# A change to a kernel

A Trainium2 kernel in Tile for eight cores. Each change is traced through the code before it is run; then its result is given, and at the end why.

## The inputs

From the reference program:

~~~python
D_MODEL = 2048
BATCH = 1
SEQ = 256
DEPTH = 2
MIX_WIDTH = D_MODEL
HEAD_DIM = 128
Q_BLOCK = 128
SB_WIDTH = MIX_WIDTH // 2
SB_HEADS = SB_WIDTH // HEAD_DIM
SC_WIDTH = MIX_WIDTH - SB_WIDTH
SC_GROUPS = SC_WIDTH // HEAD_DIM
CONV_WIDTH = 3
CHUNK = 128
SG_WIDTH = MIX_WIDTH // 2
SG_GROUP_DIM = 128
SG_GROUPS = SG_WIDTH // SG_GROUP_DIM
FOX_WIDTH = MIX_WIDTH - SG_WIDTH
FOX_HEADS = FOX_WIDTH // HEAD_DIM
IN_AB = 3 * SB_WIDTH + 3 * SC_WIDTH
IN_CD = 2 * SG_WIDTH + 3 * FOX_WIDTH + FOX_HEADS
D_FF = 5632
EPS = 1e-6
kernel_name = "hybrid_stickbreak_shortconv_chunkgmlp_fox_block"
_drawn_inputs = setup_float32
def setup_float32(seed: int = 0) -> dict:
    key = jax.random.key(0)
    ks = iter(jax.random.split(key, 32))
    f32 = jnp.float32
    def w(shape, fan_in):
        return jax.random.normal(next(ks), shape, f32) * (fan_in ** -0.5)
    def gain(n):
        return 1.0 + 0.02 * jax.random.normal(next(ks), (n,), f32)
    inp = {}
    inp["x"] = jax.random.normal(next(ks), (BATCH, SEQ, D_MODEL), f32)
    inp["l0_mix_norm_g"] = gain(D_MODEL)
    inp["l0_w_in"] = w((D_MODEL, IN_AB), D_MODEL)
    inp["l0_sc_conv_w"] = w((CONV_WIDTH, SC_WIDTH), CONV_WIDTH)
    inp["l0_w_out"] = w((MIX_WIDTH, D_MODEL), MIX_WIDTH)
    inp["l0_ffn_norm_g"] = gain(D_MODEL)
    inp["l0_ffn_up"] = w((D_MODEL, 2 * D_FF), D_MODEL)
    inp["l0_ffn_conv_w"] = w((CONV_WIDTH, 2 * D_FF), CONV_WIDTH)
    inp["l0_ffn_down"] = w((D_FF, D_MODEL), D_FF)
    inp["l1_mix_norm_g"] = gain(D_MODEL)
    inp["l1_w_in"] = w((D_MODEL, IN_CD), D_MODEL)
    inp["l1_fox_b_f"] = 1.0 + 0.5 * jax.random.normal(next(ks), (FOX_HEADS,), f32)
    inp["l1_sg_w"] = w((SG_GROUPS, CHUNK, CHUNK), CHUNK)
    inp["l1_sg_b"] = 1.0 + 0.1 * jax.random.normal(next(ks), (SG_GROUPS, CHUNK), f32)
    inp["l1_sg_norm_g"] = gain(SG_WIDTH)
    inp["l1_w_out"] = w((MIX_WIDTH, D_MODEL), MIX_WIDTH)
    inp["l1_ffn_norm_g"] = gain(D_MODEL)
    inp["l1_ffn_up"] = w((D_MODEL, 2 * D_FF), D_MODEL)
    inp["l1_ffn_conv_w"] = w((CONV_WIDTH, 2 * D_FF), CONV_WIDTH)
    inp["l1_ffn_down"] = w((D_FF, D_MODEL), D_FF)
    inp["final_norm_g"] = gain(D_MODEL)
    return inp
def setup_float32(seed=0):
    import zlib
    import numpy as np
    out = dict(_drawn_inputs(seed))
    spreads = {}
    factors = {'l0_ffn_norm_g': 4.036,
     'l1_mix_norm_g': 4.796,
     'l1_sg_norm_g': 72.167,
     'l1_ffn_norm_g': 23.494,
     'final_norm_g': 23.655,
     'l1_sg_b': 2.948,
     'l1_fox_b_f': 2.993}
    for name, (base, spread) in spreads.items():
        noise = np.random.default_rng([zlib.crc32(name.encode()), seed]).standard_normal(out[name].shape)
        drawn = base * np.exp(spread * noise) if base else spread * noise
        out[name] = __import__('jax').numpy.asarray(drawn.astype(out[name].dtype))
    for name, factor in factors.items():
        out[name] = (out[name] * factor).astype(out[name].dtype)
    return out
def setup_inputs():
    return {k: jnp.asarray(v).astype(jnp.bfloat16) for k, v in setup_float32(0).items()}
~~~

## The kernel

This version passes the check below.

~~~python
import concourse.bass as bass
from concourse import mybir
BF = mybir.dt.bfloat16
F32 = mybir.dt.float32
ALU = mybir.AluOpType
ACTF = mybir.ActivationFunctionType
AX = mybir.AxisListType
RG = [list(range(8))]
CORES = ("core_a", "core_b", "hbm")
P = 128
D = 2048
EPS = 1e-6
SCALE = 128 ** -0.5
NEG = -1e30
def input_shard_spec():
    return {
        "l0_sc_conv_w": (None, CORES),
        "l0_w_out": (None, CORES),
        "l0_ffn_norm_g": (CORES,),
        "l0_ffn_down": (CORES, None),
        "l1_mix_norm_g": (CORES,),
        "l1_fox_b_f": (CORES,),
        "l1_sg_w": (CORES, None, None),
        "l1_sg_b": (CORES, None),
        "l1_sg_norm_g": (CORES,),
        "l1_w_out": (None, CORES),
        "l1_ffn_norm_g": (CORES,),
        "l1_ffn_down": (CORES, None),
        "final_norm_g": (CORES,),
    }
def kernel(tc, ins, outs):
    nc = tc.nc
    from contextlib import ExitStack
    with ExitStack() as es:
        _body(tc, nc, ins, outs, es)
def _body(tc, nc, ins, outs, es):
    const = es.enter_context(tc.sbuf_pool(name="const", bufs=1))
    wp = es.enter_context(tc.sbuf_pool(name="wp", bufs=1))
    rp = es.enter_context(tc.sbuf_pool(name="rp", bufs=1))
    ap_ = es.enter_context(tc.sbuf_pool(name="ap", bufs=1))
    tp = es.enter_context(tc.sbuf_pool(name="tp", bufs=2))
    pp = es.enter_context(tc.psum_pool(name="pp", bufs=8))
    es.enter_context(tc.manual_schedule(engines={mybir.EngineType.SP}))
    mm = nc.tensor.matmul
    V = nc.vector
    A = nc.scalar
    def bank(dt=F32):
        return pp.tile([P, 512 if dt == F32 else 1024], dt, name="bank", tag="bank")
    x = ins["x"]
    pid = nc.sync.partition_id()
    xin = []
    for h in range(2):
        t = wp.tile([P, D], BF, name=f"xin{h}", tag=f"xin{h}")
        A.dma_start(out=t[:], in_=x[0, h * P:(h + 1) * P, :])
        xin.append(t)
    xown = ap_.tile([P, 2, 256], BF, name="xown")
    nc.sync.dma_start(out=xown[:], in_=x[0, :, bass.ds(pid * 256, 256)].rearrange("(h p) n -> p h n", p=P))
    prm = const.tile([32, P], BF, name="prm")
    def prow(r, n, src):
        A.dma_start(out=prm[r:r + n, :], in_=src)
    V.memset(prm[:], 0.0)
    prow(0, 16, ins["l0_mix_norm_g"].rearrange("(k p) -> k p", p=P))
    prow(16, 3, ins["l0_sc_conv_w"][:, :])
    prow(19, 2, ins["l0_ffn_norm_g"].rearrange("(k p) -> k p", p=P))
    prow(21, 2, ins["l1_mix_norm_g"].rearrange("(k p) -> k p", p=P))
    prow(23, 2, ins["l1_ffn_norm_g"].rearrange("(k p) -> k p", p=P))
    prow(25, 2, ins["final_norm_g"].rearrange("(k p) -> k p", p=P))
    prow(27, 1, ins["l1_sg_norm_g"].rearrange("(k p) -> k p", p=P))
    wd_hist = []
    def wload(out, in_, free=False):
        d = nc.sync.dma_start(out=out, in_=in_)
        if not free and len(wd_hist) >= 2:
            tc.add_manual_dep(d.ins, wd_hist[-2].ins.name,
                              mybir.DependencyInfo(mybir.DependencyClass.Sync, mybir.DependencyReason.DATA),
                              reason="bounded prefetch")
        if not free:
            wd_hist.append(d)
        return d
    def load_in0():
        tiles = []
        for g in range(4):
            t = wp.tile([P, 4, 6, P], BF, name=f"win0{g}", tag=f"win{g}")
            for b in range(6):
                src = ins["l0_w_in"][g * 512:(g + 1) * 512, bass.ds(pid * P + b * 1024, P)]
                wload(t[:, :, b, :], src.rearrange("(k p) n -> p k n", p=P), free=True)
            tiles.append(t)
        return tiles
    def load_in1():
        tiles = []
        order = (0, 2, 3, 1, 4)
        with nc.allow_non_contiguous_dma(reason="one forget-gate column"):
            for g in range(4):
                t = wp.tile([P, 4, 648], BF, name=f"win1{g}", tag=f"win{g}")
                for j, b in enumerate(order):
                    src = ins["l1_w_in"][g * 512:(g + 1) * 512, bass.ds(pid * P + b * 1024, P)]
                    wload(t[:, :, j * P:(j + 1) * P], src.rearrange("(k p) n -> p k n", p=P))
                src = ins["l1_w_in"][g * 512:(g + 1) * 512, bass.ds(pid + 5120, 1)]
                wload(t[:, :, 640:641], src.rearrange("(k p) n -> p k n", p=P))
                tiles.append(t)
        return tiles
    def load_out(l):
        t = wp.tile([P, 16, 256], BF, name=f"wo{l}", tag=f"wo{l}")
        for k in range(2):
            wload(t[:, 8 * k:8 * k + 8, :],
                  ins[f"l{l}_w_out"][1024 * k:1024 * (k + 1), :].rearrange("(k p) n -> p k n", p=P))
        return t
    def load_up(l):
        res = {}
        w = ins[f"l{l}_ffn_up"]
        for name, off, base, n in (("g1", 0, 0, 384), ("u1", 5632, 0, 384), ("g2", 0, 384, 320), ("u2", 5632, 384, 320)):
            t = wp.tile([P, 16, n], BF, name=f"up{l}{name}", tag=f"up{name}")
            for k in range(2):
                src = w[1024 * k:1024 * (k + 1), bass.ds(pid * 704 + off + base, n)]
                wload(t[:, 8 * k:8 * k + 8, :], src.rearrange("(k p) n -> p k n", p=P))
            res[name] = t
        t = wp.tile([P, 16, P], BF, name=f"up{l}t", tag="upt")
        V.tensor_copy(out=t[:, :, 0:64], in_=res["g2"][:, :, 256:320])
        V.tensor_copy(out=t[:, :, 64:128], in_=res["u2"][:, :, 256:320])
        res["t"] = t
        return res
    def load_down(l):
        t = wp.tile([P, 6, D], BF, name=f"wd{l}", tag="wd")
        w = ins[f"l{l}_ffn_down"]
        for k in range(0, 5, 2):
            n = 2 if k < 4 else 1
            wload(t[:, k:k + n, :], w[k * P:(k + n) * P, :].rearrange("(k p) n -> p k n", p=P))
        wload(t[0:64, 5, :], w[640:704, :])
        return t
    win0 = load_in0()
    G = nc.gpsimd
    def cmask(name, init, fill, op, cm, pat, dt=F32):
        t = const.tile([P, P], dt, name=name)
        G.memset(t[:], init)
        G.affine_select(out=t[:], in_=t[:], compare_op=op, fill=fill, base=0,
                        pattern=[[pat, P]], channel_multiplier=cm)
        return t
    identb = cmask("identb", 0.0, 1.0, ALU.not_equal, 1, -1, BF)
    identf = cmask("identf", 0.0, 1.0, ALU.not_equal, 1, -1)
    negk = cmask("negk", 0.0, NEG, ALU.is_gt, -1, 1, BF)
    negq = cmask("negq", 0.0, NEG, ALU.is_ge, 1, -1, BF)
    tinc = cmask("tinc", -1.0, 0.0, ALU.is_ge, 1, -1)
    tgt = cmask("tgt", 1.0, 0.0, ALU.is_gt, 1, -1)
    tle = cmask("tle", -1.0, 0.0, ALU.is_ge, -1, 1)
    wmask = cmask("wmask", 1.0, 0.0, ALU.is_ge, -1, 1)
    nones = const.tile([P, P], F32, name="nones")
    V.memset(nones[:], -1.0)
    ones1 = const.tile([P, 1], F32, name="ones1")
    V.memset(ones1[:], 1.0)
    mhalf = const.tile([P, 1], F32, name="mhalf")
    V.memset(mhalf[:], -0.5)
    pb = bank(BF)
    nc.tensor.transpose(pb[:, 0:32], prm[:], identb[0:32, 0:32])
    prmT = const.tile([P, 32], F32, name="prmT")
    V.tensor_copy(out=prmT[:], in_=pb[:, 0:32])
    gL0 = lambda kb: prmT[:, kb:kb + 1]
    scw = lambda j: prmT[:, 16 + j:17 + j]
    gown = {("ffn", 0): 19, ("mix", 1): 21, ("ffn", 1): 23, ("fin", 0): 25}
    sgg = prmT[:, 27:28]
    recv_mix = [rp.tile([P, 8, 256], BF, name=f"rmix{h}") for h in range(2)]
    recv_x = [rp.tile([P, 8, 256], BF, name=f"rx{h}") for h in range(2)]
    recv_y = [rp.tile([P, 8, 256], BF, name=f"ry{h}") for h in range(2)]
    recv_ss = [rp.tile([P, 8, 1], F32, name=f"rss{i}") for i in range(8)]
    recv_st = [rp.tile([P, 8, 2], F32, name=f"rst{h}") for h in range(2)]
    cc = es.enter_context(tc.collective(
        replica_groups=RG,
        shared_outs=[t[:] for t in recv_mix + recv_x + recv_y + recv_ss + recv_st],
        sems=26))
    sems = iter(cc.sems)
    def gather(dst, src, pat="R p f -> S p R f", **kw):
        s = next(sems)
        inc = cc.remote_dma_broadcast_einops(dst, src, remote_sem=s, repeat=pat)
        cc.wait_inc(s, inc, acquire=[dst])
    def alltoall(dst, src):
        s = next(sems)
        inc = cc.remote_dma_broadcast_einops(dst, src, remote_sem=s, rearrange="R p S f -> S p R f")
        cc.wait_inc(s, inc, acquire=[dst])
    xres = ap_.tile([P, 2, 256], F32, name="xres")
    def make_rstd(ss_ap):
        col = tp.tile([P, 1], F32, name="rcol")
        V.tensor_scalar(out=col[:], in0=ss_ap, scalar1=1.0 / D, scalar2=EPS, op0=ALU.mult, op1=ALU.add)
        rc = tp.tile([P, 1], F32, name="rc")
        G.tensor_tensor(out=rc[:], in0=col[:], in1=mhalf[:], op=ALU.pow)
        b = bank()
        mm(b[:, 0:P], lhsT=rc[:, 0:1].to_broadcast([P, P]), rhs=identf[:], start=True, stop=True)
        rb = tp.tile([P, P], F32, name="rb")
        A.copy(out=rb[:], in_=b[:, 0:P])
        return rc, rb
    def rstd_from_gather(ssg):
        s = tp.tile([P, 1], F32, name="sstot")
        V.tensor_reduce(out=s[:], in_=ssg[:].rearrange("p r o -> p (r o)"), axis=AX.X, op=ALU.add)
        return make_rstd(s[:])
    ssi = iter(recv_ss)
    def send_x(h, key):
        pay = tp.tile([P, 2, P], BF, name="xpay")
        gi = gown[key]
        for s in range(2):
            V.tensor_scalar(out=pay[:, s, :], in0=xres[:, s, h * P:(h + 1) * P],
                            scalar1=prmT[:, gi + s:gi + s + 1], scalar2=None, op0=ALU.mult)
        if key[0] == "fin":
            b = bank(BF)
            for s in range(2):
                nc.tensor.transpose(b[:, s * P:(s + 1) * P], pay[:, s, :], identb[:])
            pay2 = tp.tile([P, 256], BF, name="xpay2")
            A.copy(out=pay2[:], in_=b[:, 0:256])
            src = pay2[:]
        else:
            src = pay[:].rearrange("p s t -> p (s t)")
        gather(recv_x[h][:], src)
        sq = tp.tile([P, 2, P], F32, name="sq")
        V.tensor_tensor(out=sq[:], in0=xres[:, :, h * P:(h + 1) * P], in1=xres[:, :, h * P:(h + 1) * P], op=ALU.mult)
        b = bank()
        for s in range(2):
            mm(b[:, 0:1], lhsT=sq[:, s, :], rhs=ones1[:], start=(s == 0), stop=(s == 1))
        ssp = tp.tile([P, 1], F32, name="ssp")
        A.copy(out=ssp[:], in_=b[:, 0:1])
        dst = next(ssi)
        gather(dst[:], ssp[:])
        return dst
    ut = ap_.tile([P, 11, 258], BF, name="ut")
    hT = []
    rst0 = []
    for h in range(2):
        t = wp.tile([P, 16, P], BF, name=f"hT{h}", tag=f"hT{h}")
        for c in range(2):
            b = bank(BF)
            for j in range(8):
                kb = c * 8 + j
                nc.tensor.transpose(b[:, j * P:(j + 1) * P], xin[h][:, kb * P:(kb + 1) * P], identb[:])
            for j in range(8):
                kb = c * 8 + j
                if j % 2:
                    A.activation(out=t[:, kb, :], in_=b[:, j * P:(j + 1) * P], func=ACTF.Copy, scale=gL0(kb))
                else:
                    V.tensor_scalar(out=t[:, kb, :], in0=b[:, j * P:(j + 1) * P], scalar1=gL0(kb), scalar2=None, op0=ALU.mult)
        hT.append(t)
        junk = ut[:].rearrange("p a b -> p (a b)")[:, 0:D]
        ss = tp.tile([P, 1], F32, name="ss0")
        A.activation(out=junk, in_=xin[h][:], func=ACTF.Square, accum_out=ss[:])
        rst0.append(make_rstd(ss[:]))
    b = bank(BF)
    for h in range(2):
        for s in range(2):
            nc.tensor.transpose(b[:, (s * 2 + h) * P:(s * 2 + h + 1) * P], xown[:, h, s * P:(s + 1) * P], identb[:])
    V.tensor_copy(out=xres[:], in_=b[:, 0:512].rearrange("p (s t) -> p s t", s=2))
    pA = [bank() for _ in range(2)]
    pB = [bank() for _ in range(2)]
    for g in range(4):
        for h in range(2):
            for kk in range(4):
                kb = 4 * g + kk
                st, sp = kb == 0, kb == 15
                for j, blk in enumerate((0, 1, 3, 4)):
                    mm(pA[h][:, j * P:(j + 1) * P], lhsT=win0[g][:, kk, blk, :], rhs=hT[h][:, kb, :],
                       start=st and j == 0, stop=sp, skip_group_check=True)
                mm(pB[h][:, 0:P], lhsT=win0[g][:, kk, 5, :], rhs=hT[h][:, kb, :],
                   start=st, stop=sp, skip_group_check=True)
                mm(pB[h][:, P:2 * P], lhsT=hT[h][:, kb, :], rhs=win0[g][:, kk, 2, :],
                   start=False, stop=sp, skip_group_check=True)
    wo0 = load_out(0)
    cwt = {}
    def load_convw(l):
        t = const.tile([3, 2, 704], BF, name=f"cw{l}")
        w = ins[f"l{l}_ffn_conv_w"]
        for i in range(2):
            nc.sync.dma_start(out=t[:, i, :], in_=w[:, bass.ds(pid * 704 + i * 5632, 704)])
        b = bank(BF)
        for i in range(2):
            for j in range(5):
                nc.tensor.transpose(b[:, (2 * j + i) * 4:(2 * j + i) * 4 + 3], t[:, i, j * P:(j + 1) * P], identb[0:3, 0:3])
            nc.tensor.transpose(b[64 * i:64 * i + 64, 40:43], t[:, i, 640:704], identb[0:3, 0:3])
        o = const.tile([P, 44], F32, name=f"cwT{l}")
        V.tensor_copy(out=o[:].rearrange("p (i c) -> p i c", c=4)[:, :, 0:3],
                      in_=b[:, 0:44].rearrange("p (i c) -> p i c", c=4)[:, :, 0:3])
        return o
    cw0 = load_convw(0)
    up0 = load_up(0)
    wdn0 = load_down(0)
    V.memset(wdn0[64:128, 5, :], 0.0)
    vtok, ktT = [None, None], [None, None]
    cx = ap_.tile([P, 2 + 256], BF, name="cx")
    V.memset(cx[:, 0:2], 0.0)
    def mixer0(h):
        rc, rb = rst0[h]
        T = h * P
        v = ap_.tile([P, P], BF, name=f"v{h}")
        A.activation(out=v[:], in_=pB[h][:, P:2 * P], func=ACTF.Copy, scale=rc[:])
        q = tp.tile([P, P], BF, name="q")
        V.scalar_tensor_tensor(out=q[:], in0=pA[h][:, 0:P], scalar=SCALE, in1=rb[:], op0=ALU.mult, op1=ALU.mult)
        kgg = ap_.tile([P, 3, P], BF, name=f"kgg{h}")
        V.tensor_tensor(out=kgg[:], in0=pA[h][:, P:512].rearrange("p (j t) -> p j t", j=3),
                        in1=rb[:].unsqueeze(1).to_broadcast([P, 3, P]), op=ALU.mult)
        vtok[h], ktT[h] = v, kgg
        n = (h + 1) * P
        z = bank()
        for kb in range(h + 1):
            mm(z[:, kb * P:(kb + 1) * P], lhsT=ktT[kb][:, 0, :], rhs=q[:], start=(kb == 0), stop=False, skip_group_check=True)
        mm(z[:, T:T + P], lhsT=identb[:], rhs=negk[:], start=False, stop=True, skip_group_check=True)
        az = tp.tile([P, 256], F32, name="az")
        A.activation(out=az[:, 0:n], in_=z[:, 0:n], func=ACTF.Abs)
        l1 = tp.tile([P, 256], F32, name="l1")
        A.activation(out=l1[:, 0:n], in_=az[:, 0:n], func=ACTF.Exp, scale=-1.0)
        A.activation(out=l1[:, 0:n], in_=l1[:, 0:n], func=ACTF.Ln, bias=1.0)
        sp = tp.tile([P, 256], F32, name="sp")
        V.scalar_tensor_tensor(out=sp[:, 0:n], in0=z[:, 0:n], scalar=0.0, in1=l1[:, 0:n], op0=ALU.max, op1=ALU.add)
        for kb in range(h + 1):
            mm(z[:, kb * P:(kb + 1) * P], lhsT=tinc[:], rhs=sp[:, kb * P:(kb + 1) * P], start=False, stop=True, skip_group_check=True)
        if h == 1:
            mm(z[:, 0:P], lhsT=nones[:], rhs=sp[:, P:256], start=False, stop=True, skip_group_check=True)
        a = tp.tile([P, 256], BF, name="a")
        A.activation(out=a[:, 0:n], in_=z[:, 0:n], func=ACTF.Exp)
        o = bank()
        for kb in range(h + 1):
            mm(o[:, 0:P], lhsT=vtok[kb][:], rhs=a[:, kb * P:(kb + 1) * P], start=(kb == 0), stop=(kb == h))
        pay = tp.tile([P, 2, P], BF, name="mpay")
        hs = tp.tile([P, P], BF, name="hs")
        V.tensor_tensor(out=hs[:], in0=pB[h][:, 0:P], in1=rb[:], op=ALU.mult)
        V.tensor_tensor(out=cx[:, 2 + T:2 + T + P], in0=hs[:], in1=kgg[:, 2, :], op=ALU.mult)
        y = tp.tile([P, P], F32, name="yc")
        V.tensor_scalar(out=y[:], in0=cx[:, T:T + P], scalar1=scw(0), scalar2=None, op0=ALU.mult)
        for j in (1, 2):
            V.scalar_tensor_tensor(out=y[:], in0=cx[:, T + j:T + j + P], scalar=scw(j), in1=y[:], op0=ALU.mult, op1=ALU.add)
        V.tensor_tensor(out=pay[:, 1, :], in0=y[:], in1=kgg[:, 1, :], op=ALU.mult)
        A.copy(out=pay[:, 0, :], in_=o[:, 0:P])
        gather(recv_mix[h][:], pay[:].rearrange("p s t -> p (s t)"))
    def outproj(h, wo, key):
        b = bank()
        for kb in range(16):
            for cb in range(2):
                mm(b[:, cb * P:(cb + 1) * P], lhsT=wo[:, kb, cb * P:(cb + 1) * P],
                   rhs=recv_mix[h][:, kb % 8, (kb // 8) * P:(kb // 8 + 1) * P],
                   start=(kb == 0 and cb == 0), stop=(kb == 15), skip_group_check=True)
        xs = xres[:, :, h * P:(h + 1) * P]
        V.tensor_tensor(out=xs, in0=b[:, 0:256].rearrange("p (s t) -> p s t", s=2), in1=xs, op=ALU.add)
        return send_x(h, key)
    acts = []
    for h in range(2):
        t = ap_.tile([P, 6, P], BF, name=f"act{h}")
        V.memset(t[64:128, 5, :], 0.0)
        acts.append(t)
    V.memset(ut[:, :, 0:2], 0.0)
    def up(h, w, cw, ssg):
        rhs = lambda kb: recv_x[h][:, kb // 2, (kb % 2) * P:(kb % 2 + 1) * P]
        def lhs(i, kb):
            if i == 10:
                return w["t"][:, kb, :]
            n = "gu"[i % 2]
            j = i // 2
            if j < 3:
                return w[n + "1"][:, kb, j * P:(j + 1) * P]
            return w[n + "2"][:, kb, (j - 3) * P:(j - 2) * P]
        T = h * P
        rb = None
        for bk in range(3):
            blocks = list(range(4 * bk, min(4 * bk + 4, 11)))
            nb = len(blocks)
            b = bank()
            for j, i in enumerate(blocks):
                for kb in range(16):
                    mm(b[:, j * P:(j + 1) * P], lhsT=lhs(i, kb), rhs=rhs(kb),
                       start=(kb == 0), stop=(kb == 15))
            if rb is None:
                rc, rb = rstd_from_gather(ssg)
            V.tensor_tensor(out=ut[:, 4 * bk:4 * bk + nb, 2 + T:2 + T + P],
                            in0=b[:, 0:nb * P].rearrange("p (j t) -> p j t", j=nb),
                            in1=rb[:].unsqueeze(1).to_broadcast([P, nb, P]), op=ALU.mult)
            c = tp.tile([P, 4, P], BF, name="cv")
            for j, i in enumerate(blocks):
                A.activation(out=c[:, j, :], in_=ut[:, i, T:T + P], func=ACTF.Copy, scale=cw[:, 4 * i:4 * i + 1])
                for tap in (1, 2):
                    V.scalar_tensor_tensor(out=c[:, j, :], in0=ut[:, i, T + tap:T + tap + P],
                                           scalar=cw[:, 4 * i + tap:4 * i + tap + 1], in1=c[:, j, :],
                                           op0=ALU.mult, op1=ALU.add)
            sg = tp.tile([P, 2, P], BF, name="sg")
            if bk < 2:
                cv = c[:].rearrange("p (a b) t -> p a b t", b=2)
                A.activation(out=sg[:], in_=cv[:, :, 0, :], func=ACTF.Silu)
                V.tensor_tensor(out=acts[h][:, 2 * bk:2 * bk + 2, :], in0=sg[:], in1=cv[:, :, 1, :], op=ALU.mult)
            else:
                A.activation(out=sg[:, 0, :], in_=c[:, 0, :], func=ACTF.Silu)
                A.activation(out=sg[0:64, 1, :], in_=c[0:64, 2, :], func=ACTF.Silu)
                ct = tp.tile([64, P], BF, name="ct")
                A.copy(out=ct[:], in_=c[64:128, 2, :])
                V.tensor_tensor(out=acts[h][:, 4, :], in0=sg[:, 0, :], in1=c[:, 1, :], op=ALU.mult)
                V.tensor_tensor(out=acts[h][0:64, 5, :], in0=sg[0:64, 1, :], in1=ct[:], op=ALU.mult)
    ysend = [wp.tile([P, 8, 256], BF, name=f"ys{h}", tag=f"hT{h}") for h in range(2)]
    def down(h, wd):
        for bk in range(4):
            b = bank()
            for j in range(4):
                nb = 4 * bk + j
                for kk in range(6):
                    mm(b[:, j * P:(j + 1) * P], lhsT=wd[:, kk, nb * P:(nb + 1) * P], rhs=acts[h][:, kk, :],
                       start=(kk == 0), stop=(kk == 5))
            dst = ysend[h][:, 2 * bk:2 * bk + 2, :]
            src = b[:].rearrange("p (r f) -> p r f", r=2)
            if bk % 2:
                V.tensor_copy(out=dst, in_=src)
            else:
                A.copy(out=dst, in_=src)
        alltoall(recv_y[h][:], ysend[h][:])
    def ysum(h, key):
        b = bank()
        for r in range(8):
            mm(b[:, 0:256], lhsT=identb[:], rhs=recv_y[h][:, r, :], start=(r == 0), stop=(r == 7))
        xs = xres[:, :, h * P:(h + 1) * P]
        V.tensor_tensor(out=xs, in0=b[:, 0:256].rearrange("p (s t) -> p s t", s=2), in1=xs, op=ALU.add)
        return send_x(h, key)
    A.preload_act_table_set("natural_log_exp_and_others")
    for h in range(2):
        mixer0(h)
    ss = [outproj(h, wo0, ("ffn", 0)) for h in range(2)]
    for h in range(2):
        up(h, up0, cw0, ss[h])
    for h in range(2):
        down(h, wdn0)
    win1 = load_in1()
    wo1 = load_out(1)
    cw1 = load_convw(1)
    sgw = const.tile([P, P], BF, name="sgw")
    nc.sync.dma_start(out=sgw[:], in_=ins["l1_sg_w"][0, :, :])
    sgb = const.tile([P, P], BF, name="sgb")
    nc.sync.dma_start(out=sgb[:], in_=ins["l1_sg_b"][0, :].partition_broadcast(P))
    bfc = const.tile([P, 1], BF, name="bfc")
    nc.sync.dma_start(out=bfc[:], in_=ins["l1_fox_b_f"][:].partition_broadcast(P))
    up1 = load_up(1)
    wdn1 = load_down(1)
    V.memset(wdn1[64:128, 5, :], 0.0)
    b = bank(BF)
    nc.tensor.transpose(b[:, 0:P], sgw[:], identb[:])
    wsT = const.tile([P, P], BF, name="wsT")
    V.tensor_tensor(out=wsT[:], in0=b[:, 0:P], in1=wmask[:], op=ALU.mult)
    ss = [ysum(h, ("mix", 1)) for h in range(2)]
    k1, vv1, lf1 = [None, None], [None, None], [None, None]
    def in1(h, ssg):
        p1, p2 = bank(), bank()
        for kb in range(16):
            g, kk = kb // 4, kb % 4
            r = recv_x[h][:, kb // 2, (kb % 2) * P:(kb % 2 + 1) * P]
            mm(p2[:, 0:257], lhsT=r, rhs=win1[g][:, kk, 384:641], start=(kb == 0), stop=(kb == 15))
        for kb in range(16):
            g, kk = kb // 4, kb % 4
            r = recv_x[h][:, kb // 2, (kb % 2) * P:(kb % 2 + 1) * P]
            for j in range(3):
                mm(p1[:, j * P:(j + 1) * P], lhsT=win1[g][:, kk, j * P:(j + 1) * P], rhs=r,
                   start=(kb == 0 and j == 0), stop=(kb == 15), skip_group_check=True)
        rc, rb = rstd_from_gather(ssg)
        gv = ap_.tile([P, P], F32, name=f"gv{h}")
        stt = tp.tile([P, 2], F32, name="stt")
        A.activation(out=gv[:], in_=p2[:, 0:P], func=ACTF.Gelu_apprx_tanh, scale=rc[:], accum_out=stt[:, 0:1])
        junk = tp.tile([P, P], F32, name="junk2")
        A.activation(out=junk[:], in_=gv[:], func=ACTF.Square, accum_out=stt[:, 1:2])
        gather(recv_st[h][:], stt[:])
        us = tp.tile([P, P], F32, name="us")
        V.tensor_tensor(out=us[:], in0=p1[:, 0:P], in1=rb[:], op=ALU.mult)
        gu = ap_.tile([P, P], BF, name=f"gu{h}")
        A.activation(out=gu[:], in_=us[:], func=ACTF.Gelu_apprx_tanh)
        vv = ap_.tile([P, P], BF, name=f"vv{h}")
        V.tensor_scalar(out=vv[:], in0=p2[:, P:256], scalar1=rc[:], scalar2=None, op0=ALU.mult)
        q = tp.tile([P, P], BF, name="q")
        V.scalar_tensor_tensor(out=q[:], in0=p1[:, P:256], scalar=SCALE, in1=rb[:], op0=ALU.mult, op1=ALU.mult)
        k = ap_.tile([P, P], BF, name=f"k1{h}")
        V.tensor_tensor(out=k[:], in0=p1[:, 256:384], in1=rb[:], op=ALU.mult)
        f = tp.tile([P, 1], F32, name="f")
        V.scalar_tensor_tensor(out=f[:], in0=p2[:, 256:257], scalar=rc[:], in1=bfc[:], op0=ALU.mult, op1=ALU.add)
        fa = tp.tile([P, 1], F32, name="fa")
        A.activation(out=fa[:], in_=f[:], func=ACTF.Abs)
        A.activation(out=fa[:], in_=fa[:], func=ACTF.Exp, scale=-1.0)
        A.activation(out=fa[:], in_=fa[:], func=ACTF.Ln, bias=1.0)
        lf = ap_.tile([P, 1], F32, name=f"lf{h}")
        V.scalar_tensor_tensor(out=lf[:], in0=f[:], scalar=0.0, in1=fa[:], op0=ALU.min, op1=ALU.subtract)
        k1[h], vv1[h], lf1[h] = k, vv, lf
        return gv, gu, q
    def mixer1(h, st):
        gv, gu, q = st
        T = h * P
        n = (h + 1) * P
        lg = bank()
        for kb in range(h + 1):
            mm(lg[:, kb * P:(kb + 1) * P], lhsT=q[:], rhs=k1[kb][:], start=(kb == 0), stop=False, skip_group_check=True)
        mm(lg[:, T:T + P], lhsT=identb[:], rhs=negq[:], start=False, stop=False, skip_group_check=True)
        for kb in range(h + 1):
            mm(lg[:, kb * P:(kb + 1) * P], lhsT=lf1[kb][:, 0:1].to_broadcast([P, P]), rhs=(tgt if kb == 0 else tle)[:],
               start=False, stop=True, skip_group_check=True)
        nmx = tp.tile([P, 1], F32, name="nmx")
        V.tensor_reduce(out=nmx[:], in_=lg[:, 0:n], axis=AX.X, op=ALU.max, negate=True)
        p = tp.tile([P, 256], F32, name="pexp")
        sm = tp.tile([P, 1], F32, name="sm")
        A.activation(out=p[:, 0:n], in_=lg[:, 0:n], func=ACTF.Exp, bias=nmx[:], accum_out=sm[:])
        V.reciprocal(out=sm[:], in_=sm[:])
        pb_ = tp.tile([P, 256], BF, name="pb")
        V.tensor_scalar(out=pb_[:, 0:n], in0=p[:, 0:n], scalar1=sm[:], scalar2=None, op0=ALU.mult)
        tb = bank(BF)
        for kb in range(h + 1):
            nc.tensor.transpose(tb[:, kb * P:(kb + 1) * P], pb_[:, kb * P:(kb + 1) * P], identb[:])
        pT = tp.tile([P, 256], BF, name="pT")
        A.copy(out=pT[:, 0:n], in_=tb[:, 0:n])
        o = bank()
        for kb in range(h + 1):
            mm(o[:, 0:P], lhsT=vv1[kb][:], rhs=pT[:, kb * P:(kb + 1) * P], start=(kb == 0), stop=(kb == h))
        pay = tp.tile([P, 2, P], BF, name="mpay")
        A.copy(out=pay[:, 1, :], in_=o[:, 0:P])
        tot = tp.tile([P, 2], F32, name="tot")
        V.tensor_reduce(out=tot[:], in_=recv_st[h][:].rearrange("p r s -> p s r"), axis=AX.X, op=ALU.add)
        V.tensor_scalar(out=tot[:], in0=tot[:], scalar1=1.0 / 1024, scalar2=None, op0=ALU.mult)
        var = tp.tile([P, 1], F32, name="var")
        V.tensor_tensor(out=var[:], in0=tot[:, 0:1], in1=tot[:, 0:1], op=ALU.mult)
        V.tensor_tensor(out=var[:], in0=tot[:, 1:2], in1=var[:], op=ALU.subtract)
        V.tensor_scalar(out=var[:], in0=var[:], scalar1=0.0, scalar2=EPS, op0=ALU.max, op1=ALU.add)
        G.tensor_tensor(out=var[:], in0=var[:], in1=mhalf[:], op=ALU.pow)
        vn = tp.tile([P, P], BF, name="vn")
        V.tensor_scalar(out=vn[:], in0=gv[:], scalar1=tot[:, 0:1], scalar2=var[:], op0=ALU.subtract, op1=ALU.mult)
        mx = bank()
        mm(mx[:, 0:P], lhsT=vn[:], rhs=wsT[:], start=True, stop=True)
        m2 = tp.tile([P, P], F32, name="m2")
        V.scalar_tensor_tensor(out=m2[:], in0=mx[:, 0:P], scalar=sgg, in1=sgb[:], op0=ALU.mult, op1=ALU.add)
        V.tensor_tensor(out=pay[:, 0, :], in0=m2[:], in1=gu[:], op=ALU.mult)
        gather(recv_mix[h][:], pay[:].rearrange("p s t -> p (s t)"))
    st = [in1(h, ss[h]) for h in range(2)]
    for h in range(2):
        mixer1(h, st[h])
    ss = [outproj(h, wo1, ("ffn", 1)) for h in range(2)]
    for h in range(2):
        up(h, up1, cw1, ss[h])
    for h in range(2):
        down(h, wdn1)
    ss = [ysum(h, ("fin", 0)) for h in range(2)]
    for h in range(2):
        s = tp.tile([P, 1], F32, name="sstot")
        V.tensor_reduce(out=s[:], in_=ss[h][:].rearrange("p r o -> p (r o)"), axis=AX.X, op=ALU.add)
        V.tensor_scalar(out=s[:], in0=s[:], scalar1=1.0 / D, scalar2=EPS, op0=ALU.mult, op1=ALU.add)
        G.tensor_tensor(out=s[:], in0=s[:], in1=mhalf[:], op=ALU.pow)
        o = wp.tile([P, D], BF, name=f"o{h}", tag=f"xin{h}")
        V.tensor_scalar(out=o[:], in0=recv_x[h][:].rearrange("p r f -> p (r f)"), scalar1=s[:], scalar2=None, op0=ALU.mult)
        nc.sync.dma_start(out=outs[0][0, h * P:(h + 1) * P, :], in_=o[:])
~~~

## The check

Each version is built for the chip and then run in the instruction-level simulator with its race detector on. The run must end, and the outputs must be finite and agree with the reference within bounds. A version can fail by a data race, a semaphore race, a deadlock, NaN or inf, wrong values, a read of memory that it has not written, or a refusal by the build. The simulator fills memory that was never written with NaN and refuses most reads of bytes that still belong to an earlier tile. Tile gives a tile its slot at its first write; tiles of one tag take their slots in the order in which the code first writes them, while other ready work may be reordered; a deadlock over slots is found when the kernel is built.

## Change 1, to the kernel above

~~~diff
--- before.py
+++ after.py
@@ -47,12 +47,12 @@
     def bank(dt=F32):
         return pp.tile([P, 512 if dt == F32 else 1024], dt, name="bank", tag="bank")
     x = ins["x"]
+    xt = wp.tile([P, 2, D], BF, name="xt", tag="wd")
+    xin = []
+    for h in range(2):
+        nc.sync.dma_start(out=xt[:, h, :], in_=x[0, h * P:(h + 1) * P, :])
+        xin.append(xt[:, h, :])
     pid = nc.sync.partition_id()
-    xin = []
-    for h in range(2):
-        t = wp.tile([P, D], BF, name=f"xin{h}", tag=f"xin{h}")
-        A.dma_start(out=t[:], in_=x[0, h * P:(h + 1) * P, :])
-        xin.append(t)
     xown = ap_.tile([P, 2, 256], BF, name="xown")
     nc.sync.dma_start(out=xown[:], in_=x[0, :, bass.ds(pid * 256, 256)].rearrange("(h p) n -> p h n", p=P))
     prm = const.tile([32, P], BF, name="prm")
@@ -77,26 +77,26 @@
             wd_hist.append(d)
         return d
     def load_in0():
-        tiles = []
-        for g in range(4):
-            t = wp.tile([P, 4, 6, P], BF, name=f"win0{g}", tag=f"win{g}")
-            for b in range(6):
-                src = ins["l0_w_in"][g * 512:(g + 1) * 512, bass.ds(pid * P + b * 1024, P)]
-                wload(t[:, :, b, :], src.rearrange("(k p) n -> p k n", p=P), free=True)
-            tiles.append(t)
+        tiles = {}
+        for grp in ((0, 1, 2), (4, 5, 3)):
+            for b in grp:
+                tiles[b] = wp.tile([P, 16, P], BF, name=f"win0{b}", tag=f"win{b}")
+            for kh in range(2):
+                for b in grp:
+                    src = ins["l0_w_in"][kh * 1024:(kh + 1) * 1024, bass.ds(pid * P + b * 1024, P)]
+                    wload(tiles[b][:, 8 * kh:8 * kh + 8, :], src.rearrange("(k p) n -> p k n", p=P), free=True)
         return tiles
     def load_in1():
-        tiles = []
-        order = (0, 2, 3, 1, 4)
-        with nc.allow_non_contiguous_dma(reason="one forget-gate column"):
-            for g in range(4):
-                t = wp.tile([P, 4, 648], BF, name=f"win1{g}", tag=f"win{g}")
-                for j, b in enumerate(order):
-                    src = ins["l1_w_in"][g * 512:(g + 1) * 512, bass.ds(pid * P + b * 1024, P)]
-                    wload(t[:, :, j * P:(j + 1) * P], src.rearrange("(k p) n -> p k n", p=P))
-                src = ins["l1_w_in"][g * 512:(g + 1) * 512, bass.ds(pid + 5120, 1)]
-                wload(t[:, :, 640:641], src.rearrange("(k p) n -> p k n", p=P))
-                tiles.append(t)
+        tiles = {}
+        for j, b in enumerate((1, 4, 2, 3, 0)):
+            n = 129 if b == 4 else P
+            tiles[b] = wp.tile([P, 16, 130 if b == 4 else P], BF, name=f"win1{b}", tag=f"win{j}")
+            src = ins["l1_w_in"][:, bass.ds(pid * P + b * 1024, P)]
+            wload(tiles[b][:, :, 0:P], src.rearrange("(k p) n -> p k n", p=P))
+            if b == 4:
+                with nc.allow_non_contiguous_dma(reason="one forget-gate column"):
+                    src = ins["l1_w_in"][:, bass.ds(pid + 5120, 1)]
+                    wload(tiles[b][:, :, P:P + 1], src.rearrange("(k p) n -> p k n", p=P))
         return tiles
     def load_out(l):
         t = wp.tile([P, 16, 256], BF, name=f"wo{l}", tag=f"wo{l}")
@@ -114,8 +114,6 @@
                 wload(t[:, 8 * k:8 * k + 8, :], src.rearrange("(k p) n -> p k n", p=P))
             res[name] = t
         t = wp.tile([P, 16, P], BF, name=f"up{l}t", tag="upt")
-        V.tensor_copy(out=t[:, :, 0:64], in_=res["g2"][:, :, 256:320])
-        V.tensor_copy(out=t[:, :, 64:128], in_=res["u2"][:, :, 256:320])
         res["t"] = t
         return res
     def load_down(l):
@@ -216,7 +214,7 @@
         dst = next(ssi)
         gather(dst[:], ssp[:])
         return dst
-    ut = ap_.tile([P, 11, 258], BF, name="ut")
+    ut = ap_.tile([P, 11, 258], F32, name="ut")
     hT = []
     rst0 = []
     for h in range(2):
@@ -235,7 +233,7 @@
         hT.append(t)
         junk = ut[:].rearrange("p a b -> p (a b)")[:, 0:D]
         ss = tp.tile([P, 1], F32, name="ss0")
-        A.activation(out=junk, in_=xin[h][:], func=ACTF.Square, accum_out=ss[:])
+        A.activation(out=junk, in_=xin[h], func=ACTF.Square, accum_out=ss[:])
         rst0.append(make_rstd(ss[:]))
     b = bank(BF)
     for h in range(2):
@@ -244,18 +242,14 @@
     V.tensor_copy(out=xres[:], in_=b[:, 0:512].rearrange("p (s t) -> p s t", s=2))
     pA = [bank() for _ in range(2)]
     pB = [bank() for _ in range(2)]
-    for g in range(4):
-        for h in range(2):
-            for kk in range(4):
-                kb = 4 * g + kk
-                st, sp = kb == 0, kb == 15
-                for j, blk in enumerate((0, 1, 3, 4)):
-                    mm(pA[h][:, j * P:(j + 1) * P], lhsT=win0[g][:, kk, blk, :], rhs=hT[h][:, kb, :],
-                       start=st and j == 0, stop=sp, skip_group_check=True)
-                mm(pB[h][:, 0:P], lhsT=win0[g][:, kk, 5, :], rhs=hT[h][:, kb, :],
-                   start=st, stop=sp, skip_group_check=True)
-                mm(pB[h][:, P:2 * P], lhsT=hT[h][:, kb, :], rhs=win0[g][:, kk, 2, :],
-                   start=False, stop=sp, skip_group_check=True)
+    for ps, blks in ((pA, (0, 1, 2)), (pB, (4, 5, 3))):
+        for kh in range(2):
+            for j, blk in enumerate(blks):
+                for h in range(2):
+                    for kb in range(8 * kh, 8 * kh + 8):
+                        w, xk = win0[blk][:, kb, :], hT[h][:, kb, :]
+                        mm(ps[h][:, j * P:(j + 1) * P], lhsT=xk if blk == 2 else w, rhs=w if blk == 2 else xk,
+                           start=(kb == 0 and j == 0), stop=(kb == 15), skip_group_check=True)
     wo0 = load_out(0)
     cwt = {}
     def load_convw(l):
@@ -277,23 +271,37 @@
     wdn0 = load_down(0)
     V.memset(wdn0[64:128, 5, :], 0.0)
     vtok, ktT = [None, None], [None, None]
-    cx = ap_.tile([P, 2 + 256], BF, name="cx")
+    cx = ap_.tile([P, 2 + 256], F32, name="cx")
     V.memset(cx[:, 0:2], 0.0)
+    gpay = [None, None]
+    def conv0(h):
+        rb = rst0[h][1]
+        T = h * P
+        g3 = tp.tile([P, 3, P], F32, name="g3")
+        V.tensor_tensor(out=g3[:], in0=pB[h][:, 0:384].rearrange("p (j t) -> p j t", j=3),
+                        in1=rb[:].unsqueeze(1).to_broadcast([P, 3, P]), op=ALU.mult)
+        V.tensor_tensor(out=cx[:, 2 + T:2 + T + P], in0=g3[:, 0, :], in1=g3[:, 1, :], op=ALU.mult)
+        y = tp.tile([P, P], F32, name="yc")
+        V.tensor_scalar(out=y[:], in0=cx[:, T:T + P], scalar1=scw(0), scalar2=None, op0=ALU.mult)
+        for j in (1, 2):
+            V.scalar_tensor_tensor(out=y[:], in0=cx[:, T + j:T + j + P], scalar=scw(j), in1=y[:], op0=ALU.mult, op1=ALU.add)
+        V.tensor_tensor(out=gpay[h][:, 1, :], in0=y[:], in1=g3[:, 2, :], op=ALU.mult)
+        gather(recv_mix[h][:], gpay[h][:].rearrange("p s t -> p (s t)"))
     def mixer0(h):
         rc, rb = rst0[h]
         T = h * P
+        gpay[h] = tp.tile([P, 2, P], BF, name="mpay")
         v = ap_.tile([P, P], BF, name=f"v{h}")
-        A.activation(out=v[:], in_=pB[h][:, P:2 * P], func=ACTF.Copy, scale=rc[:])
+        A.activation(out=v[:], in_=pA[h][:, 2 * P:3 * P], func=ACTF.Copy, scale=rc[:])
         q = tp.tile([P, P], BF, name="q")
         V.scalar_tensor_tensor(out=q[:], in0=pA[h][:, 0:P], scalar=SCALE, in1=rb[:], op0=ALU.mult, op1=ALU.mult)
-        kgg = ap_.tile([P, 3, P], BF, name=f"kgg{h}")
-        V.tensor_tensor(out=kgg[:], in0=pA[h][:, P:512].rearrange("p (j t) -> p j t", j=3),
-                        in1=rb[:].unsqueeze(1).to_broadcast([P, 3, P]), op=ALU.mult)
-        vtok[h], ktT[h] = v, kgg
+        k0 = ap_.tile([P, P], BF, name=f"k0{h}")
+        V.tensor_tensor(out=k0[:], in0=pA[h][:, P:2 * P], in1=rb[:], op=ALU.mult)
+        vtok[h], ktT[h] = v, k0
         n = (h + 1) * P
         z = bank()
         for kb in range(h + 1):
-            mm(z[:, kb * P:(kb + 1) * P], lhsT=ktT[kb][:, 0, :], rhs=q[:], start=(kb == 0), stop=False, skip_group_check=True)
+            mm(z[:, kb * P:(kb + 1) * P], lhsT=ktT[kb][:], rhs=q[:], start=(kb == 0), stop=False, skip_group_check=True)
         mm(z[:, T:T + P], lhsT=identb[:], rhs=negk[:], start=False, stop=True, skip_group_check=True)
         az = tp.tile([P, 256], F32, name="az")
         A.activation(out=az[:, 0:n], in_=z[:, 0:n], func=ACTF.Abs)
@@ -311,17 +319,7 @@
         o = bank()
         for kb in range(h + 1):
             mm(o[:, 0:P], lhsT=vtok[kb][:], rhs=a[:, kb * P:(kb + 1) * P], start=(kb == 0), stop=(kb == h))
-        pay = tp.tile([P, 2, P], BF, name="mpay")
-        hs = tp.tile([P, P], BF, name="hs")
-        V.tensor_tensor(out=hs[:], in0=pB[h][:, 0:P], in1=rb[:], op=ALU.mult)
-        V.tensor_tensor(out=cx[:, 2 + T:2 + T + P], in0=hs[:], in1=kgg[:, 2, :], op=ALU.mult)
-        y = tp.tile([P, P], F32, name="yc")
-        V.tensor_scalar(out=y[:], in0=cx[:, T:T + P], scalar1=scw(0), scalar2=None, op0=ALU.mult)
-        for j in (1, 2):
-            V.scalar_tensor_tensor(out=y[:], in0=cx[:, T + j:T + j + P], scalar=scw(j), in1=y[:], op0=ALU.mult, op1=ALU.add)
-        V.tensor_tensor(out=pay[:, 1, :], in0=y[:], in1=kgg[:, 1, :], op=ALU.mult)
-        A.copy(out=pay[:, 0, :], in_=o[:, 0:P])
-        gather(recv_mix[h][:], pay[:].rearrange("p s t -> p (s t)"))
+        A.copy(out=gpay[h][:, 0, :], in_=o[:, 0:P])
     def outproj(h, wo, key):
         b = bank()
         for kb in range(16):
@@ -353,6 +351,9 @@
         for bk in range(3):
             blocks = list(range(4 * bk, min(4 * bk + 4, 11)))
             nb = len(blocks)
+            if bk == 2 and h == 0:
+                V.tensor_copy(out=w["t"][:, :, 0:64], in_=w["g2"][:, :, 256:320])
+                V.tensor_copy(out=w["t"][:, :, 64:128], in_=w["u2"][:, :, 256:320])
             b = bank()
             for j, i in enumerate(blocks):
                 for kb in range(16):
@@ -363,14 +364,14 @@
             V.tensor_tensor(out=ut[:, 4 * bk:4 * bk + nb, 2 + T:2 + T + P],
                             in0=b[:, 0:nb * P].rearrange("p (j t) -> p j t", j=nb),
                             in1=rb[:].unsqueeze(1).to_broadcast([P, nb, P]), op=ALU.mult)
-            c = tp.tile([P, 4, P], BF, name="cv")
+            c = tp.tile([P, 4, P], F32, name="cv")
             for j, i in enumerate(blocks):
                 A.activation(out=c[:, j, :], in_=ut[:, i, T:T + P], func=ACTF.Copy, scale=cw[:, 4 * i:4 * i + 1])
                 for tap in (1, 2):
                     V.scalar_tensor_tensor(out=c[:, j, :], in0=ut[:, i, T + tap:T + tap + P],
                                            scalar=cw[:, 4 * i + tap:4 * i + tap + 1], in1=c[:, j, :],
                                            op0=ALU.mult, op1=ALU.add)
-            sg = tp.tile([P, 2, P], BF, name="sg")
+            sg = tp.tile([P, 2, P], F32, name="sg")
             if bk < 2:
                 cv = c[:].rearrange("p (a b) t -> p a b t", b=2)
                 A.activation(out=sg[:], in_=cv[:, :, 0, :], func=ACTF.Silu)
@@ -378,7 +379,7 @@
             else:
                 A.activation(out=sg[:, 0, :], in_=c[:, 0, :], func=ACTF.Silu)
                 A.activation(out=sg[0:64, 1, :], in_=c[0:64, 2, :], func=ACTF.Silu)
-                ct = tp.tile([64, P], BF, name="ct")
+                ct = tp.tile([64, P], F32, name="ct")
                 A.copy(out=ct[:], in_=c[64:128, 2, :])
                 V.tensor_tensor(out=acts[h][:, 4, :], in0=sg[:, 0, :], in1=c[:, 1, :], op=ALU.mult)
                 V.tensor_tensor(out=acts[h][0:64, 5, :], in0=sg[0:64, 1, :], in1=ct[:], op=ALU.mult)
@@ -408,6 +409,8 @@
     A.preload_act_table_set("natural_log_exp_and_others")
     for h in range(2):
         mixer0(h)
+    for h in range(2):
+        conv0(h)
     ss = [outproj(h, wo0, ("ffn", 0)) for h in range(2)]
     for h in range(2):
         up(h, up0, cw0, ss[h])
@@ -433,16 +436,15 @@
     k1, vv1, lf1 = [None, None], [None, None], [None, None]
     def in1(h, ssg):
         p1, p2 = bank(), bank()
-        for kb in range(16):
-            g, kk = kb // 4, kb % 4
-            r = recv_x[h][:, kb // 2, (kb % 2) * P:(kb % 2 + 1) * P]
-            mm(p2[:, 0:257], lhsT=r, rhs=win1[g][:, kk, 384:641], start=(kb == 0), stop=(kb == 15))
-        for kb in range(16):
-            g, kk = kb // 4, kb % 4
-            r = recv_x[h][:, kb // 2, (kb % 2) * P:(kb % 2 + 1) * P]
-            for j in range(3):
-                mm(p1[:, j * P:(j + 1) * P], lhsT=win1[g][:, kk, j * P:(j + 1) * P], rhs=r,
+        xk = lambda kb: recv_x[h][:, kb // 2, (kb % 2) * P:(kb % 2 + 1) * P]
+        for j, (blk, n) in enumerate(((1, P), (4, P + 1))):
+            for kb in range(16):
+                mm(p2[:, j * P:j * P + n], lhsT=xk(kb), rhs=win1[blk][:, kb, 0:n],
                    start=(kb == 0 and j == 0), stop=(kb == 15), skip_group_check=True)
+        for j, blk in ((1, 2), (2, 3), (0, 0)):
+            for kb in range(16):
+                mm(p1[:, j * P:(j + 1) * P], lhsT=win1[blk][:, kb, :], rhs=xk(kb),
+                   start=(kb == 0 and j == 1), stop=(kb == 15), skip_group_check=True)
         rc, rb = rstd_from_gather(ssg)
         gv = ap_.tile([P, P], F32, name=f"gv{h}")
         stt = tp.tile([P, 2], F32, name="stt")
@@ -529,6 +531,6 @@
         V.tensor_reduce(out=s[:], in_=ss[h][:].rearrange("p r o -> p (r o)"), axis=AX.X, op=ALU.add)
         V.tensor_scalar(out=s[:], in0=s[:], scalar1=1.0 / D, scalar2=EPS, op0=ALU.mult, op1=ALU.add)
         G.tensor_tensor(out=s[:], in0=s[:], in1=mhalf[:], op=ALU.pow)
-        o = wp.tile([P, D], BF, name=f"o{h}", tag=f"xin{h}")
+        o = wp.tile([P, D], BF, name=f"o{h}", tag=f"win{h}")
         V.tensor_scalar(out=o[:], in0=recv_x[h][:].rearrange("p r f -> p (r f)"), scalar1=s[:], scalar2=None, op0=ALU.mult)
         nc.sync.dma_start(out=outs[0][0, h * P:(h + 1) * P, :], in_=o[:])
~~~

### Trace

1. The hunks, in order.
- The `xin0`/`xin1` tiles become one `xt` `[P, 2, D]` BF with tag `wd`, loaded on SP before `partition_id`.
- `load_in0` makes six `[P,16,P]` tiles on tags `win0`..`win5`. `load_in1` makes five tiles on `win0`..`win4`, and block 4 is 130 wide.
- The `upt` copies move from `load_up` into `up` at `bk == 2 and h == 0`.
- `ut`, `cx`, `cv`, `sg` and `ct` become F32. The Square activation reads `xin[h]` without `[:]`.
- The first projection is regrouped: `pA` takes blocks 0, 1, 2 and `pB` takes 4, 5, 3.
- `mixer0` loses its convolution to `conv0`. `kgg` is replaced by `k0`, `hs` goes, and `g3` and `gpay` come in. `conv0` runs after both `mixer0` calls.
- `in1` reads per-block tiles into `p2` and `p1`.
- `o{h}` moves to tag `win{h}`.

2. `xt` on tag `wd`, bufs=1. Could `load_down(0)` block SP for ever? The second holder `wd0` is first written by `wload(t[:, k:k + n, :], ...)`. It waits for the last readers of `xt`, which are the 32 transposes into `hT` and the two Square activations. These need `identb` from GpSimd, `prmT` from the ACT-issued DMAs, and banks. None needs an SP DMA that stands behind `wd0`. The slot is freed and SP goes on. Rows: `xt[:, h, :]` is written whole before `xin[h][:, kb*P:...]` is read.

3. First projection. Trip `kh=0, j=0, h=0, kb=0`: `start` is true, so the bank's bits are cleared. At j=1, kb=0 there is no start; those columns' bits are clear, so the write overwrites. At kh=1, kb=8..15 it accumulates, and kb=15 stops. The Trainium skill's PSUM page allows exactly this: first_mm only on the first matmul in a bank, with disjoint columns for later groups. h=1 has its own bank with its own start.
Weights: `tiles[b][:, 8*kh:8*kh+8]` holds rows kh*1024 on, so index kb is row block kb, matching `hT[h][:, kb, :]`.
Columns: `pA` is q, k, and v with operands swapped (tokens on partitions). The `v` read `2*P:3*P` fits that.

4. `conv0`. `g3[0]` is block 4, `g3[1]` is block 5, `g3[2]` is block 3. The old code multiplied `hs` (5) by `kgg[2]` (4) and gated with `kgg[1]` (3), which is the same product. For h=0, `cx[:, 0:2]` comes from the memset and 2..129 from this call. For h=1, `cx[:, 128:256]` reads columns 128, 129 from h=0 and the rest from its own write. `gpay[h]` half 0 is written in `mixer0`, half 1 in `conv0`, and only then sent. Both `mpay` slots (bufs=2) are live and no third is needed until `mixer1`.
Could the two `rb` slots be taken early? The third `rb` is made in `up`, after `conv0` in code order, so no cycle over the `rb` slots arises.

5. PSUM slots. `pA` and `pB` hold four of eight banks until `mixer0`/`conv0`. The `load_convw` bank and z, o, z, o rotate through the other four. Each z or o is released by work that needs no later bank than its own pair. No cycle appears.

6. `upt`. `w["t"]` is written at h=0, bk=2 before lhs(10) reads it in that block; h=1 reads the same bytes. For l=1 the first write comes in `up(0, up1, ...)`, after `up(1, up0, ...)` has read the old one. Source slices `256:320` of `g2` and `u2` are loaded by `load_up`. This closes.

7. `in1`. `p2`: block 1 in columns 0..127, block 4 with the gate column in 128..256, start only at j=0, kb=0. Readers take 0:P, P:256 and 256:257, matching. `p1`: the first issued pair is (1, 2), and `start` is `kb == 0 and j == 1`, which is that one. Column 0 holds block 0, column 1 block 2, column 2 block 3, as the readers `us`, `q` and `k` expect. Column 129 of the 130-wide tile is never read.

8. Remote buffers. A new write to `recv_x[0]` in round ("ffn",1) needs every core's `recv_mix[0]` payload, which needs that core's `p1` and `p2` and hence all its `recv_x[0]` reads. The number and order of `next(sems)` calls are the same on all cores. `o0` takes `win0` after block 1 of `win1`, and `o1` takes `win1` after block 4; both finished in `in1`.

9. F32 operands. `c[64:128, 2, :]` is copied by ACT to `ct`, and `sg[0:64]` and `ct` both start at partition 0, so VectorE has its two SBUF inputs in one quadrant. `junk` takes 2048 of 2838 `ut` elements. All legal.

10. Space per partition in bytes, each tile padded to 32. The SBUF page gives 224 KiB less 16 KiB scratch, about 208 KiB = 212992.
- const: prm, identb, negk, negq 1024; identf, nones 1024; four masks 2048; ones1, mhalf 64; prmT 128; cw 5632; cwT 384; sgw, sgb, wsT 768; bfc 32. Sum 11104.
- wp: win 5*4096+4160=24640; wo 16384; up 2*12288+2*10240=45056; upt 4096; wd 24576; hT 8192. Sum 122944.
- rp: 24576+256+128=24960.
- ap: xown 1024; xres 2048; ut 11360; cx 1056; v 512; k0 512; act 3072; gv 1024; gu, vv, k1 1536; lf 64. Sum 22208.
- tp, one buffer: rb, xpay, xpay2 1536; sq 1024; q 256; az, l1, sp 3072; a, mpay, yc 1536; g3 1536; cv 2048; sg 1024; ct 512; junk2, us 1024; pexp 1024; pb, pT 1024; vn 256; m2 512; twelve small ones 384. Sum 16768, times two 33536.
Total 11104+122944+24960+22208+33536 = 214752. That is 1760 over.

11. Does the same count accept the passing kernel? wp is 24576+8192 in place of 24640, so 131072. ap is 17056 with BF `ut`, BF `cx` and `kgg`. tp is 13696*2 = 27392. Total 11104+131072+24960+17056+27392 = 211584, which is 1408 under 212992. The count and the limit agree with the passing version.

12. Does padding decide it? Without it, about 862 bytes go from the new total, leaving about 213890, still about 900 over. All five pools stay open to the end through `es`, so no tag is given back. The 8192 saved on `xin` is outrun by `ut` (+5664), `g3` (+3072), `cv` (+2048), `sg`, `ct` and `cx`.

13. Weighing. Dataflow, banks, slots and remote ordering all close. What remains is the SBUF sum, over by 900 to 1760 bytes against a limit that the page words as about 208 KiB; the allocator's exact limit is not printed. A refusal for space would be met at build, before any run. The forecast is a build refusal; should the limit be a little looser, the version would be expected to pass, its riskiest access being the `xt` slot, closed by its last transposes and Square reads.

Verdict before the run: the build refuses it (chance of passing: 39 in 100).

### Result

The version was refused by the build.

~~~text
ValueError: Not enough space for pool "tp" with 32.75 kb per partition, max_allocated=0 in MemoryType.SB. There was 30.875 kb per partition left
Pool allocated at kernel.py:48
~~~

## Trying a fix

Step 10 found this. Its 33536 bytes for `tp` are the message's 32.75 kb; 30.875 kb were left, so 1920 bytes are missing. The new `g3` costs 3072. Letting it share the tag of `cv`, first written later in `up`, keeps every F32 operand.

~~~diff
--- before.py
+++ after.py
@@ -278,5 +278,5 @@
         rb = rst0[h][1]
         T = h * P
-        g3 = tp.tile([P, 3, P], F32, name="g3")
+        g3 = tp.tile([P, 3, P], F32, name="g3", tag="cv")
         V.tensor_tensor(out=g3[:], in0=pB[h][:, 0:384].rearrange("p (j t) -> p j t", j=3),
                         in1=rb[:].unsqueeze(1).to_broadcast([P, 3, P]), op=ALU.mult)
@@ -365,5 +365,5 @@
                             in0=b[:, 0:nb * P].rearrange("p (j t) -> p j t", j=nb),
                             in1=rb[:].unsqueeze(1).to_broadcast([P, nb, P]), op=ALU.mult)
-            c = tp.tile([P, 4, P], F32, name="cv")
+            c = tp.tile([P, 4, P], F32, name="cv", tag="cv")
             for j, i in enumerate(blocks):
                 A.activation(out=c[:, j, :], in_=ut[:, i, T:T + P], func=ACTF.Copy, scale=cw[:, 4 * i:4 * i + 1])
~~~

The shared slot stays at 2048 bytes, so `tp` falls to 30464 bytes, 29.75 kb, which is 1.125 kb below what was left. The two `g3` tiles fill both slots, and their last readers stand in `conv0`, before the first `cv` is written in `up`; no cycle over slots arises. The remaining risk is a fault in the regrouped projections or the `xt` slot that the space refusal hid. Chance of passing: 86 in 100.

The patched version passed the check.

The run confirms that the pools now fit and that no other fault in change 1 shows in the check; the patched version was not run on a chip. The patch cures the fault and keeps the change whole. One tag for `yc`, `us`, `m2` and `junk2` would save 3072 bytes too, untried.

## Why change 1 failed

The rule is a sum: every pool stays open through `es`, so the bytes of all five pools, each tag counted `bufs` times, must fit together in SBUF's usable part of a partition, which the Trainium skill's SBUF page puts at about 208 KiB.

Against the passing kernel, F32 `cv`, `sg` and `ct` and the new `g3` add 6656 over both buffers of `tp`, and losing `hs` gives back 512. In `ap`, F32 `ut` and `cx` add 6176, and `k0` in place of `kgg` saves 1024. Moving `xt` onto `tag="wd"` saves 8192 in `wp`, of which the regrouped `win` tiles take back 64, so 8128 net. The net growth is 3168 bytes. BF tiles had protected the passing kernel, with about 1248 bytes spare.

On a chip. The build refuses this version, so no program exists and nothing reaches a chip.

The trace in hindsight. Steps 10 to 12 decided it, by the real cause.

Step 10's "That is 1760 over" holds only against its assumed limit: the shortage was 1920 bytes. The first four pools recount to 181216, which with the 31616 left makes a limit of 212832, or 160 bytes below the assumed 212992; the printed code does not show what holds those 160.

Step 11's "1408 under 212992" is right as a subtraction, but under the real limit the spare is 1248. Step 13's "over by 900 to 1760 bytes" misses 1920.

The doubt over the exact limit is settled against the version. Steps 2 to 9 could not be tested on the refused version; the patched version, which keeps all that they trace, passed.

To carry over. When a change widens tiles to F32 or adds tiles while sharing tags elsewhere, add up every pool in bytes, multiplying by `bufs`, and compare with what SBUF leaves; a large saving in one pool can be smaller than the growth in the others.
